# Final residual and output norm: block transposes on the vector engine into SBUF with an added projection, in place of tensor-engine transposes seeded into PSUM

A Trainium2 kernel in raw Bass, reviewed for correctness before it was run.

## The reference

~~~python
import jax, jax.numpy as jnp
from jax import lax
import numpy as np
D_MODEL = 1024
BATCH = 1
SEQ = 512
DEPTH = 1
GRID_W = 64
NA_WIDTH = D_MODEL // 2
NA_HEADS = 8
NA_HEAD_DIM = NA_WIDTH // NA_HEADS
WIN_ROWS_MAX = 8
WIN_COLS = 16
POOL_WIDTH = D_MODEL - NA_WIDTH
POOL_WINDOWS = (2, 4, 8, 16)
POOL_GROUPS = len(POOL_WINDOWS)
POOL_GROUP_DIM = POOL_WIDTH // POOL_GROUPS
MIX_WIDTH = NA_WIDTH + POOL_WIDTH
IN_WIDTH = 3 * NA_WIDTH + POOL_WIDTH
D_FF = -(-8 * D_MODEL // (3 * 256)) * 256
EPS = 1e-6
def rms_norm(x, g):
    xf = x.astype(jnp.float32)
    y = xf * lax.rsqrt(jnp.mean(xf * xf, axis=-1, keepdims=True) + EPS)
    return (y * g.astype(jnp.float32)).astype(x.dtype)
def neighbourhood_attention(q, k, v, rpb):
    B, T, H, Dh = q.shape
    rows = T // GRID_W
    wr = min(WIN_ROWS_MAX, rows)
    q = q.reshape(B, rows, GRID_W, H, Dh)
    k = k.reshape(B, rows, GRID_W, H, Dh)
    v = v.reshape(B, rows, GRID_W, H, Dh)
    row_start = jnp.clip(jnp.arange(rows) - wr // 2, 0, rows - wr)
    cols = jnp.arange(GRID_W)
    col_idx = jnp.clip(cols - WIN_COLS // 2, 0, GRID_W - WIN_COLS)[:, None] + jnp.arange(WIN_COLS)
    col_rel = col_idx - cols[:, None] + (WIN_COLS - 1)
    rpb_cols = rpb.astype(jnp.float32)[:, :, col_rel]
    scale = Dh ** -0.5
    def one_row(r):
        rs = row_start[r]
        kb = lax.dynamic_slice_in_dim(k, rs, wr, axis=1)
        vb = lax.dynamic_slice_in_dim(v, rs, wr, axis=1)
        kg = kb[:, :, col_idx]
        vg = vb[:, :, col_idx]
        qr = lax.dynamic_index_in_dim(q, r, axis=1, keepdims=False)
        row_rel = rs + jnp.arange(wr) - r + (WIN_ROWS_MAX - 1)
        bias = jnp.transpose(rpb_cols[:, row_rel], (0, 2, 1, 3))
        s = jnp.einsum('bqhd,bwqkhd->bhqwk', qr, kg,
                       preferred_element_type=jnp.float32) * scale + bias[None]
        p = jax.nn.softmax(s.reshape(B, H, GRID_W, wr * WIN_COLS), axis=-1)
        p = p.reshape(B, H, GRID_W, wr, WIN_COLS).astype(v.dtype)
        return jnp.einsum('bhqwk,bwqkhd->bqhd', p, vg)
    out = lax.map(one_row, jnp.arange(rows))
    return jnp.moveaxis(out, 0, 1).reshape(B, T, H * Dh)
def multiscale_pool(u, w_pool, pool_scale):
    B, T, C = u.shape
    uf = u.astype(jnp.float32)
    csum = jnp.concatenate([jnp.zeros((B, 1, C), jnp.float32), jnp.cumsum(uf, axis=1)], axis=1)
    t = jnp.arange(T)
    outs = []
    for g, w in enumerate(POOL_WINDOWS):
        sl = slice(g * POOL_GROUP_DIM, (g + 1) * POOL_GROUP_DIM)
        lo = jnp.clip(t - w // 2, 0, T)
        hi = jnp.clip(t + w // 2, 0, T)
        cg = csum[:, :, sl]
        mean = (cg[:, hi] - cg[:, lo]) / (hi - lo).astype(jnp.float32)[:, None]
        outs.append(mean - uf[:, :, sl])
    d = jnp.stack(outs, axis=2).astype(u.dtype)
    y = jnp.einsum('btgc,gcd->btgd', d, w_pool).reshape(B, T, C)
    return y * pool_scale
def first_inputs(seed: int = 0) -> dict:
    key = jax.random.key(seed)
    ks = jax.random.split(key, 14)
    f32 = jnp.float32
    nrm = lambda k, shape, fan_in: jax.random.normal(k, shape, f32) * fan_in ** -0.5
    gain = lambda k, shape: 1.0 + 0.02 * jax.random.normal(k, shape, f32)
    return {
        "x": jax.random.normal(ks[0], (BATCH, SEQ, D_MODEL), f32),
        "norm1_g": gain(ks[1], (DEPTH, D_MODEL)),
        "w_in": nrm(ks[2], (DEPTH, D_MODEL, IN_WIDTH), D_MODEL),
        "q_norm_g": gain(ks[3], (DEPTH, NA_HEAD_DIM)),
        "k_norm_g": gain(ks[4], (DEPTH, NA_HEAD_DIM)),
        "rpb": 0.1 * jax.random.normal(ks[5], (DEPTH, NA_HEADS, 2 * WIN_ROWS_MAX - 1, 2 * WIN_COLS - 1), f32),
        "w_pool": nrm(ks[6], (DEPTH, POOL_GROUPS, POOL_GROUP_DIM, POOL_GROUP_DIM), POOL_GROUP_DIM),
        "pool_scale": gain(ks[7], (DEPTH, POOL_WIDTH)),
        "w_out": nrm(ks[8], (DEPTH, MIX_WIDTH, D_MODEL), MIX_WIDTH),
        "norm2_g": gain(ks[9], (DEPTH, D_MODEL)),
        "w_gate": nrm(ks[10], (DEPTH, D_MODEL, D_FF), D_MODEL),
        "w_up": nrm(ks[11], (DEPTH, D_MODEL, D_FF), D_MODEL),
        "w_down": nrm(ks[12], (DEPTH, D_FF, D_MODEL), D_FF),
    }
def first_block(x, norm1_g, w_in, q_norm_g, k_norm_g, rpb, w_pool, pool_scale, w_out,
              norm2_g, w_gate, w_up, w_down):
    B, T, _ = x.shape
    for l in range(DEPTH):
        h = rms_norm(x, norm1_g[l])
        proj = h @ w_in[l]
        q = proj[..., :NA_WIDTH].reshape(B, T, NA_HEADS, NA_HEAD_DIM)
        k = proj[..., NA_WIDTH:2 * NA_WIDTH].reshape(B, T, NA_HEADS, NA_HEAD_DIM)
        v = proj[..., 2 * NA_WIDTH:3 * NA_WIDTH].reshape(B, T, NA_HEADS, NA_HEAD_DIM)
        u = proj[..., 3 * NA_WIDTH:]
        q = rms_norm(q, q_norm_g[l])
        k = rms_norm(k, k_norm_g[l])
        a = neighbourhood_attention(q, k, v, rpb[l])
        p = multiscale_pool(u, w_pool[l], pool_scale[l])
        x = x + jnp.concatenate([a, p], axis=-1) @ w_out[l]
        h2 = rms_norm(x, norm2_g[l])
        x = x + (jax.nn.silu(h2 @ w_gate[l]) * (h2 @ w_up[l])) @ w_down[l]
    return x
HEAD_DIM = 64
N_HEADS = 8
N_KV_HEADS = 2
GROUP = N_HEADS // N_KV_HEADS
WINDOW = 128
BLOCK = 128
ATTN_SCALE = HEAD_DIM ** -0.5
ATTN_WIDTH = N_HEADS * HEAD_DIM
KV_WIDTH = N_KV_HEADS * HEAD_DIM
CONV_GROUPS = 8
CONV_WIDTH = CONV_GROUPS * 64
CONV_K = 3
IN_WIDTH_2 = ATTN_WIDTH + 2 * KV_WIDTH + 3 * CONV_WIDTH + 2 * D_MODEL
D_FF_2 = 2816
FFN_CONV_K = 3
NORM_EPS = 1e-5
def rms_norm_2(x, g):
    xf = x.astype(jnp.float32)
    y = xf * lax.rsqrt(jnp.mean(xf * xf, axis=-1, keepdims=True) + NORM_EPS)
    return (y * g.astype(jnp.float32)).astype(x.dtype)
def causal_depthwise_conv(x, w):
    k_width, ch = w.shape
    return lax.conv_general_dilated(
        x, w[:, None, :].astype(x.dtype), window_strides=(1,), padding=((k_width - 1, 0),),
        dimension_numbers=("NWC", "WIO", "NWC"), feature_group_count=ch)
def sliding_window_attention(q, k, v, sinks):
    b, s, _ = q.shape
    nb = s // BLOCK
    q = q.reshape(b, nb, BLOCK, N_KV_HEADS, GROUP, HEAD_DIM)
    k = k.reshape(b, nb, BLOCK, N_KV_HEADS, HEAD_DIM)
    v = v.reshape(b, nb, BLOCK, N_KV_HEADS, HEAD_DIM)
    def with_prev(t):
        prev = jnp.pad(t, ((0, 0), (1, 0), (0, 0), (0, 0), (0, 0)))[:, :-1]
        return jnp.concatenate([prev, t], axis=2)
    kw, vw = with_prev(k), with_prev(v)
    scores = jnp.einsum("bnqhgd,bnkhd->bnhgqk", q, kw).astype(jnp.float32) * ATTN_SCALE
    qi = jnp.arange(BLOCK)[:, None]
    kj = jnp.arange(2 * BLOCK)[None, :]
    dist = qi + BLOCK - kj
    band = (dist >= 0) & (dist < WINDOW)
    real = (jnp.arange(nb)[:, None, None] > 0) | (kj[None] >= BLOCK)
    mask = band[None] & real
    scores = jnp.where(mask[None, :, None, None], scores, -jnp.inf)
    sink = jnp.broadcast_to(sinks.astype(jnp.float32).reshape(1, 1, N_KV_HEADS, GROUP, 1, 1),
                            scores.shape[:-1] + (1,))
    probs = jax.nn.softmax(jnp.concatenate([scores, sink], axis=-1), axis=-1)[..., :-1]
    out = jnp.einsum("bnhgqk,bnkhd->bnqhgd", probs.astype(v.dtype), vw)
    return out.reshape(b, s, ATTN_WIDTH)
def second_inputs(seed: int = 0) -> dict:
    key = jax.random.key(seed)
    ks = jax.random.split(key, 16)
    f32 = jnp.float32
    def nrm(k, shape, scale):
        return jax.random.normal(k, shape, f32) * scale
    return {
        "x": nrm(ks[0], (BATCH, SEQ, D_MODEL), 1.0),
        "mix_norm": 1.0 + nrm(ks[1], (DEPTH, D_MODEL), 0.02),
        "w_in": nrm(ks[2], (DEPTH, D_MODEL, IN_WIDTH_2), D_MODEL ** -0.5),
        "b_in": nrm(ks[3], (DEPTH, IN_WIDTH_2), 0.02),
        "sinks": nrm(ks[4], (DEPTH, N_HEADS), 0.5),
        "conv_w": nrm(ks[5], (DEPTH, CONV_K, CONV_WIDTH), CONV_K ** -0.5),
        "w_attn_branch": nrm(ks[6], (DEPTH, ATTN_WIDTH, D_MODEL), ATTN_WIDTH ** -0.5),
        "w_conv_branch": nrm(ks[7], (DEPTH, CONV_WIDTH, D_MODEL), CONV_WIDTH ** -0.5),
        "w_out": nrm(ks[8], (DEPTH, D_MODEL, D_MODEL), D_MODEL ** -0.5),
        "ffn_norm": 1.0 + nrm(ks[9], (DEPTH, D_MODEL), 0.02),
        "w_up": nrm(ks[10], (DEPTH, D_MODEL, 2 * D_FF_2), D_MODEL ** -0.5),
        "ffn_conv_w": nrm(ks[11], (DEPTH, FFN_CONV_K, 2 * D_FF_2), FFN_CONV_K ** -0.5),
        "w_down": nrm(ks[12], (DEPTH, D_FF_2, D_MODEL), D_FF_2 ** -0.5),
        "final_norm": 1.0 + nrm(ks[13], (D_MODEL,), 0.02),
    }
def second_block(x, mix_norm, w_in, b_in, sinks, conv_w, w_attn_branch, w_conv_branch, w_out,
              ffn_norm, w_up, ffn_conv_w, w_down, final_norm):
    h = x
    splits = np.cumsum([ATTN_WIDTH, KV_WIDTH, KV_WIDTH, CONV_WIDTH, CONV_WIDTH, CONV_WIDTH, D_MODEL])
    for l in range(DEPTH):
        xn = rms_norm_2(h, mix_norm[l])
        proj = jnp.einsum("bsd,dp->bsp", xn, w_in[l]) + b_in[l]
        q, k, v, cb, cc, cx, ga, gc = jnp.split(proj, splits, axis=-1)
        attn = sliding_window_attention(q, k, v, sinks[l])
        conv = cb * causal_depthwise_conv(cc * cx, conv_w[l])
        merged = (jax.nn.sigmoid(ga) * jnp.einsum("bsc,cd->bsd", attn, w_attn_branch[l])
                  + jax.nn.sigmoid(gc) * jnp.einsum("bsc,cd->bsd", conv, w_conv_branch[l]))
        h = h + jnp.einsum("bsd,de->bse", merged, w_out[l])
        hn = rms_norm_2(h, ffn_norm[l])
        up = causal_depthwise_conv(jnp.einsum("bsd,df->bsf", hn, w_up[l]), ffn_conv_w[l])
        gate, val = jnp.split(up, 2, axis=-1)
        h = h + jnp.einsum("bsf,fd->bsd", jax.nn.silu(gate) * val, w_down[l])
    return rms_norm_2(h, final_norm)
def setup_inputs(seed=0):
    out = dict(first_inputs(seed))
    for name, value in second_inputs(seed + 1).items():
        if name != "x":
            out[name + "_2"] = value
    return out
def reference(
    x, norm1_g, w_in, q_norm_g, k_norm_g, rpb, w_pool, pool_scale, w_out, norm2_g, w_gate, w_up,
    w_down, mix_norm_2, w_in_2, b_in_2, sinks_2, conv_w_2, w_attn_branch_2, w_conv_branch_2,
    w_out_2, ffn_norm_2, w_up_2, ffn_conv_w_2, w_down_2, final_norm_2,
):
    x = first_block(
        x, norm1_g, w_in, q_norm_g, k_norm_g, rpb, w_pool, pool_scale, w_out, norm2_g, w_gate,
        w_up, w_down,
    )
    return second_block(
        x, mix_norm_2, w_in_2, b_in_2, sinks_2, conv_w_2, w_attn_branch_2, w_conv_branch_2,
        w_out_2, ffn_norm_2, w_up_2, ffn_conv_w_2, w_down_2, final_norm_2,
    )
_drawn_inputs = setup_inputs
def setup_inputs(seed=0):
    import zlib
    import numpy as np
    out = dict(_drawn_inputs(seed))
    spreads = {}
    factors = {'norm1_g': 3.579,
     'q_norm_g': 8.0,
     'k_norm_g': 8.0,
     'rpb': 5.164,
     'pool_scale': 4.05,
     'norm2_g': 3.542,
     'mix_norm_2': 3.828,
     'b_in_2': 3.375,
     'sinks_2': 64.0,
     'ffn_norm_2': 23.24,
     'final_norm_2': 7.721}
    for name, (base, spread) in spreads.items():
        noise = np.random.default_rng([zlib.crc32(name.encode()), seed]).standard_normal(out[name].shape)
        drawn = base * np.exp(spread * noise) if base else spread * noise
        out[name] = __import__('jax').numpy.asarray(drawn.astype(out[name].dtype))
    for name, factor in factors.items():
        out[name] = (out[name] * factor).astype(out[name].dtype)
    return out
~~~

## The kernel before

This version passed the check below.

Parts that the change does not touch are left out, as marked.

~~~python
from contextlib import ExitStack
import concourse.bass as bass
from concourse import mybir
ALU = mybir.AluOpType
ACT = mybir.ActivationFunctionType
F32 = mybir.dt.float32
F32R = mybir.dt.float32r
AX_X = mybir.AxisListType.X
P = 128
MASKED = -1e30
def two_blocks(
    nc, x, norm1_g, w_in, q_norm_g, k_norm_g, rpb, w_pool, pool_scale, w_out, norm2_g, w_gate, w_up,
    w_down, mix_norm_2, w_in_2, b_in_2, sinks_2, conv_w_2, w_attn_branch_2, w_conv_branch_2,
    w_out_2, ffn_norm_2, w_up_2, ffn_conv_w_2, w_down_2, final_norm_2, out,
):
    T, D = x.shape[1], x.shape[2]
    KC = D // P
    NT = T // P
    F = w_gate.shape[2]
    FC = F // P
    assert (T, D, F, w_up_2.shape[2]) == (512, 1024, 2816, 2 * F)
    HALF = KC * P
    GROUPS = [(g, min(KC, FC - g)) for g in range(0, FC, KC)]
    HEADS, HD = 8, 64
    GRID = 64
    ROWS = T // GRID
    RB, CB = rpb.shape[2], rpb.shape[3]
    UNITS = 16
    QUARTERS = 4
    QC = KC // QUARTERS
# ... lines 31 to 33 left out
    FFN_PANELS = FC + len(GROUPS) * D // 256
# ... lines 35 to 38 left out
    PANELS = FFN2 + FFN_PANELS
    with ExitStack() as ctx:
        def sb(name, shape, dt=F32):
            return ctx.enter_context(nc.sbuf_tensor(name, shape, dt))
        def sem(name):
            return ctx.enter_context(nc.semaphore(name))
        ps = ctx.enter_context(nc.psum_tensor("ps", [P, 8, 512], F32))
# ... lines 46 to 84 left out
        V_ROWS = [0, 0, 0]
# ... lines 86 to 96 left out
        Q_ROW = V_ROWS[0]
        V_ROWS[0] += 2
        taps = ffn_conv_w_2[0].rearrange("t (r c) -> t r c", c=P)
        FR = 2 * FC
# ... lines 101 to 103 left out
        NV = sum(V_ROWS)
# ... lines 105 to 114 left out
        PAD = 8
        U = T + 2 * PAD
# ... lines 117 to 120 left out
        BR = 256
        BIAS_ROWS = [(c, 0, (ROWS - 1) * CB + 24) if c < 8 else (c, 8, (ROWS - 1) * CB + 23) for c in range(16)]
# ... lines 123 to 134 left out
        CZ = T + 4
# ... lines 136 to 196 left out
        pt_ready = sem("pt_ready")
        pv_done = sem("pv_done")
        heads_hi = sem("heads_hi")
        heads_ready = sem("heads_ready")
        pads_cleared = sem("pads_cleared")
        win_step = sem("win_step")
        pool_in = sem("pool_in")
        pool_mm = sem("pool_mm")
        pool_hi = sem("pool_hi")
        pool_ready = sem("pool_ready")
        in2_biased = sem("in2_biased")
        k2_ready = sem("k2_ready")
        cz_ready = sem("cz_ready")
        tap_act = sem("tap_act")
        tap_vec = sem("tap_vec")
        conv_gated = sem("conv_gated")
        conv_hi = sem("conv_hi")
        conv_ready = sem("conv_ready")
        gate_done = sem("gate_done")
        mix_step = sem("mix_step")
        merged_hi = sem("merged_hi")
        merged_ready = sem("merged_ready")
        f_tap_act = sem("f_tap_act")
        f_tap_vec = sem("f_tap_vec")
        f_silu = sem("f_silu")
        f_prod = sem("f_prod")
        f_hi = sem("f_hi")
        f_ready = sem("f_ready")
        gain_landed = sem("gain_landed")
        y_part = [sem(f"y_part{i}") for i in range(3)]
        y_squared = [sem(f"y_squared{i}") for i in range(3)]
        y_gained = sem("y_gained")
        y_biased = sem("y_biased")
        y_rooted = sem("y_rooted")
        y_inverted = sem("y_inverted")
        waits_passed = sem("waits_passed")
        y_vec = sem("y_vec")
        y_act = sem("y_act")
        out_landed = sem("out_landed")
        def chunk(t, k):
            return t[:, bass.ds(k * T, T)]
        WARM_FIRST, WARM_NEXT = 6, 4
        def first_cols(q, m):
            return slice(m * HALF + q * QC * P, m * HALF + (q + 1) * QC * P)
        def low_of(t):
            return t.bitcast(F32)
        def bank(n, m):
            return ps[:, (2 * (n % 2) if n >= 0 else 6) + m, :]
        def static(n):
            return isinstance(n, int)
        def ffn_plan(base):
            plan, n = [], base
            for f0, nf in GROUPS:
                plan.append((n, n + nf, f0, nf))
                n += nf + D // 256
            return plan
        def squares_before(r):
            return NT + KC * (r - 1) if r else 0
        SPAN = UNITS + 3
        def beside(first, count, units):
            steps = [(n, m, k) for n in range(first, first + count) for m in range(2)
# ... lines 258 to 261 left out
        QK = [("qk"[c % 2], c // 2) for c in range(8)]
        HALF_QK = len(QK) // 2
# ... lines 264 to 280 left out
        Q_TAKE_AT, K_TAKE_AT, SUMS_QK_AT, ROOTS_AT, INVERT_AT = 1, 3, 4, 5, 5
        SPREAD_AT, NORM_AT = {6: (4, 5), 8: (6, 7)}, {7: (4, 5), 9: (6, 7)}
        V_TURN_AT, V_TAKE_AT = {0: (0, 1), 7: (2, 3)}, 6
        V_COPY_AT = {1: (0, 1), 8: (2, 3)}
        SUMS_AT = {8: (0, (0,)), 9: (1, (0, 1)), 11: (2, (0,)), 12: (2, (1, 2)),
                   13: (3, (0,)), 14: (3, (1, 2)), 15: (3, (3,))}
        MEANS_AT, POOL_AT = {9: 0, 10: 1, 13: 2, 16: 3}, {10: 0, 11: 1, 14: 2, 17: 3}
        OUT1_AT = {13: 0, 14: 4, 15: 1, 16: 5, 17: 2, 18: 6}
        AFTER = 2
        BESIDE2 = beside(IN2 + 4, 5, SPAN) + [[] for _ in range(AFTER)]
        IN2_ORDER = (0, 1, 2, 3, 5, 7, 6, 8, 4)
        CONV_PART = {IN2 + 3: (0, 0), IN2 + 4: (1, 0), IN2 + 5: (2, 0),
                     IN2 + 6: (1, 1), IN2 + 7: (2, 1), IN2 + 8: (0, 1)}
        def ends(part):
            return [u for u, steps in enumerate(BESIDE2) for n, m, k in steps
                    if CONV_PART[n][0] == part and k == KC - 2]
        CX_END, CB_END = ends(2), [0, 0] + ends(0)
        CONV_AT = [(x + 1, x + 2, max(x + 3, y + 1), max(x + 3, y + 1) + 1) for x, y in zip(CX_END, CB_END)]
# ... lines 299 to 307 left out
        LAST = PANELS - D // 256
        def y_bank(t, half):
            return ps[:, 4 * (1 - half) + t, :]
        def y_half(half):
            return slice(512 * half, 512 * half + 512)
        Y_PARTS = ((0, slice(0, 512)), (1, slice(0, 256)), (1, slice(256, 512)))
# ... lines 314 to 332 left out
        def _(sp):
# ... lines 334 to 336 left out
            def load(n, s, srcs, chunks=KC):
                for m, src in enumerate(srcs):
                    if not static(n) or n >= 2:
                        sp.wait_ge(w_lo_ready, 2 * n + m - 3)
                    sp.dma_start(
                        w_stage[:, s, m * HALF:(m + 1) * HALF].rearrange("p (k c) -> p k c", c=P)[:, 0:chunks, :],
# ... lines 343 to 483 left out
        def _(act):
# ... lines 485 to 535 left out
            def qk_squares(c):
                act.wait_ge(evacuated, 2 * qk_panel(c) + qk_block(c) + 1)
                if c >= HALF_QK:
                    act.wait_ge(qk_spread, HALF_QK)
                act.activation(qk_scratch(c), qk_chunk(c), ACT.Square).then_inc(qk_squared, 1)
            act.wait_ge(eps_ready, 1)
            def qk_roots(half):
                act.wait_ge(qk_summed, HALF_QK * (half + 1))
                act.activation(qk_root[:, :], ps[:, 4, :], ACT.Sqrt, scale=qk_scale[:, 0:1],
                               bias=qk_scale[:, 1:2]).then_inc(qk_rooted, 1)
# ... lines 546 to 592 left out
            def update_norm(n0, r, gain):
                with act.Fori(0, 2) as i:
                    for j in range(2):
                        n = n0 + 2 * i + j
                        for e in range(2):
                            m = 4 * i + 2 * j + e
                            ahead(n, (n0 + j) % 2, [e])
                            wait_apart(evacuated, 2 * n + e + 1)
                            norm_chunk(r, m, e, gain)
            def ffn(base, r, second):
                done = FC if second else 0
                for gi, (n0, nd, f0, nf) in enumerate(ffn_plan(base)):
                    if gi == 0:
                        norm_root(r)
                    with act.Fori(0, nf // 2) as i:
                        for j in range(2):
# ... lines 609 to 612 left out
                            ahead(n, (n0 + j) % 2)
                            wait_apart(evacuated, 2 * n + 1)
                            if second:
                                c = f0 + j + 2 * i
                                act.activation(gate, f_in[:, j, 2:2 + T], ACT.Copy,
                                               scale=col("fconv2", c)).then_inc(f_tap_act, 1)
                                wait_apart(evacuated, 2 * n + 2)
                                act.activation(up, f_in[:, 2 + j, 2:2 + T], ACT.Copy,
                                               scale=col("fconv2", c + FC)).then_inc(f_tap_act, 1)
# ... lines 622 to 633 left out
            def add_bias(ap, n, m, b):
                act.wait_ge(evacuated, 2 * n + m + 1)
                act.activation(ap, ap, ACT.Identity, bias=col("b_in", b)).then_inc(in2_biased, 1)
            norm_root(2)
# ... lines 638 to 666 left out
                        part, half = CONV_PART[n]
                        if part == 2:
                            add_bias(cx[:, m, :], n, m, 14 + 2 * half + m)
            def gate_pair(m, behind=2, n=None):
                for e in range(2):
                    if n is not None:
                        ahead(n, (MIX2 + 1) % 2, [e])
                    wait_apart(evacuated, 2 * MIX2 + 4 * m + behind + 1 + e)
                    act.activation(gates[:, e, :], gates[:, e, :], ACT.Sigmoid,
                                   bias=col("b_in", 18 + KC * e + m)).then_inc(gate_done, 1)
            def merged_high(m):
                act.wait_ge(mix_step, 3 * m + 3)
                act.activation(chunk(g_hi, m), chunk(merged, m), ACT.Copy).then_inc(merged_hi, 1)
            ahead(MIX2, MIX2 % 2)
            gate_pair(0, 0)
            ahead(MIX2 + 1, (MIX2 + 1) % 2)
            with act.Fori(1, KC - 1) as i:
                ahead(MIX2 + 2 * i, MIX2 % 2)
                gate_pair(i, n=MIX2 + 1 + 2 * i)
            ahead(OUT2 - 2, OUT2 % 2)
            for m in range(KC - 1):
                merged_high(m)
            gate_pair(KC - 1)
            ahead(OUT2 - 1, (OUT2 - 1) % 2)
            merged_high(KC - 1)
            update_norm(OUT2, 3, "ffn")
            ffn(FFN2, 3, True)
            act.activation(rms_col[:, 0:1], eps[:, 1:2], ACT.Sqrt)
            def y_squares(part, t):
                half, c = Y_PARTS[part]
                act.wait_ge(y_part[part], t + 1)
                act.activation(y_out[:, t, y_half(half)][:, c], y_bank(t, half)[:, c], ACT.Square,
                               scale=float(D) ** -0.5, accum_out=y_sq[:, part, t:t + 1])\
                   .then_inc(y_squared[part], 1)
            ahead(LAST, LAST % 2)
            for t in range(NT - 1):
                y_squares(0, t)
            act.wait_ge(y_part[0], NT)
            for m in range(2):
                high_part(LAST + 3, (LAST + 1) % 2, m, LAST)
            y_squares(0, NT - 1)
            for t in range(NT):
                y_squares(1, t)
            for t in range(NT):
                y_squares(2, t)
                act.wait_ge(y_squared[2], t + 1)
                act.wait_ge(y_biased, NT + t + 1)
                act.activation(rms_col[:, t:t + 1], y_sq[:, 2, t:t + 1], ACT.Sqrt,
                               bias=y_bias[:, t:t + 1]).then_inc(y_rooted, 1)
                act.wait_ge(y_gained, t + 1)
                act.wait_ge(y_inverted, t + 1)
                act.activation(y_out[:, t, y_half(0)], y_out[:, t, y_half(0)], ACT.Copy, scale=rs_col[:, t:t + 1])\
                   .then_inc(y_act, 1)
            act.wait_ge(y_act, NT)
            act.dma_start(out[0, (NT - 1) * P:NT * P, y_half(0)], y_out[:, NT - 1, y_half(0)])\
               .then_inc(out_landed, 16)
        @block.vector
        def _(dve):
            def take_in(n, m, par, out):
                dve.wait_ge(mm_done, 2 * n + m + 1)
                dve.tensor_tensor(out, bank(par, m), rs[:, :], ALU.mult).then_inc(evacuated, 1)
            def add_squares(r, m, squares):
                dve.wait_ge(x_squared, squares_before(r) + m + 1)
                if not static(m) or m:
                    dve.wait_ge(sq_added, squares_before(r) + m)
                dve.wait_ge(sum_cleared, r)
                dve.tensor_tensor(sq_sum[:, :], sq_sum[:, :], squares, ALU.add).then_inc(sq_added, 1)
            def x_low(r, m, gain):
                dve.wait_ge(x_scaled, KC * r + m + 1)
# ... lines 736 to 756 left out
            for a in range(4):
                ins = dve.memset(head_rows[32 * a:32 * a + 2, HD:P], 1.0)
            ins.then_inc(head_rows_step, 1)
            dve.wait_ge(head_rows_step, 2)
            for a in range(4):
                dve.memset(head_rows[32 * a:32 * a + 1, HD:P], 0.0)
                ins = dve.memset(head_rows[32 * a:32 * a + 1, 0:HD], 1.0)
            ins.then_inc(head_rows_step, 1)
            dve.wait_ge(norm1_turned, 1)
            dve.tensor_copy(vec[:, 0:KC], ps[:, 5, 0:KC]).then_inc(norm1_ready, 1)
            def x_take(m):
                dve.wait_ge(x_turned, m + 1)
                dve.tensor_copy(chunk(xT, m), ps[:, m % 4, :]).then_inc(x_ready, 1)
            def x_low_of_bank(m):
                dve.wait_ge(x_scaled, m + 1)
# ... lines 772 to 784 left out
            def q_take(c):
                n, m = qk_panel(c), qk_block(c)
                dve.wait_ge(mm_done, 2 * n + m + 1)
                b = bank(n or -1, m)
                dve.tensor_tensor(inner_q(qk_chunk(c)), inner(b), inner(rs[:, :]), ALU.mult)
                dve.tensor_tensor(border_q(qk_chunk(c)), border(b), border(rs[:, :]),
                                  ALU.mult).then_inc(evacuated, 1)
            def k_take(c):
                take_in(qk_panel(c), qk_block(c), qk_panel(c), qk_chunk(c))
            def qk_invert(half):
                dve.wait_ge(qk_rooted, half + 1)
                dve.reciprocal(qk_root[:, :], qk_root[:, :]).then_inc(qk_inverted, 1)
            def qk_norm(c):
# ... lines 798 to 800 left out
            def v_take(n, m):
                if n == 5:
                    dve.wait_ge(v_turned, m + 1)
                dve.wait_ge(mm_done, 2 * n + m + 1)
                dve.tensor_tensor(v_t[:, m, 0:T].rearrange("p (j w c) -> p j w c", j=4, c=16),
                                  by_chunk(bank(n, m)), by_chunk(rs[:, :]), ALU.mult).then_inc(evacuated, 1)
            def v_copy(a):
                dve.wait_ge(v_turned, a + 1)
                dve.tensor_copy(v1[:, :, a * P:(a + 1) * P],
                                v_bank(a).rearrange("p (j c) -> p j c", j=4)).then_inc(v_ready, 1)
            def normalise(u, p):
# ... lines 812 to 814 left out
                if u >= UNITS:
                    dve.wait_ge(sink_done, u - UNITS + 1)
                    dve.tensor_tensor(exp_all[:, i, :], total, exp_sink[:, i, :], ALU.add).then_inc(sum_ready, 1)
                    dve.wait_ge(sum_ready, u - UNITS + 1)
                    total = exp_all[:, i, :]
                dve.reciprocal(inv_sum[:, i, :], total).then_inc(inv_ready, 1)
                dve.wait_ge(inv_ready, u + 1)
                for b in range(2):
                    q = probs(p, u)[:, b * 256:(b + 1) * 256]
                    ins = dve.tensor_scalar(q, q, inv_sum[:, i, b:b + 1], None, ALU.mult)
                ins.then_inc(probs_ready, 1)
            def negated_scores(u, p, tables, factor, bound):
                for i, table in enumerate(tables):
                    c = slice(i * 256, (i + 1) * 256)
                    ins = dve.tensor_tensor_reduce(
                        out=probs(p, u)[:, c], in0=ps[:, 4 + u % 2, c], in1=table, scale=-factor,
                        scalar=bound, op0=ALU.add, op1=ALU.min, accum_out=neg_max[:, u % 2, i:i + 1])
                ins.then_inc(scores_read, 1)
            for c in (0, 2):
                q_take(c)
# ... lines 835 to 845 left out
            def pool_sums(g, doublings):
                m = g % 2
                body = u_pad[:, m, PAD:PAD + T]
                if 0 in doublings:
# ... lines 850 to 852 left out
                    take_in(n, m, n, body)
                    dve.wait_ge(evacuated, 2 * n + m + 1)
                for k in doublings:
                    d = 1 << k
# ... lines 857 to 859 left out
                    dve.tensor_tensor(win[:, k % 2, 0:n_in - d], src[:, 0:n_in - d], src[:, d:n_in],
                                      ALU.add).then_inc(win_step, 1)
            def pool_means(g):
                m = g % 2
# ... lines 864 to 927 left out
            def update(n, e, par, m):
                dve.wait_ge(mm_done, 2 * n + e + 1)
                dve.tensor_tensor(chunk(xT, m), chunk(xT, m), bank(par, e), ALU.add).then_inc(evacuated, 1)
            def update_norm(n0, r, gain):
                with dve.Fori(0, 2) as i:
                    for j in range(2):
# ... lines 934 to 936 left out
                        for e in range(2):
                            dve.wait_ge(evacuated, 2 * n + e + 1)
                            norm_low(r, 4 * i + 2 * j + e, e, gain)
            def ffn(base, r, second):
                done = FC if second else 0
                norm_factor(r)
                for gi, (n0, nd, f0, nf) in enumerate(ffn_plan(base)):
                    with dve.Fori(0, nf // 2) as i:
                        for j in range(2):
# ... lines 946 to 950 left out
                            if second:
                                c = f0 + j + 2 * i
                                for tap in range(2):
                                    for e in range(2):
# ... lines 955 to 957 left out
                                        else:
                                            dve.wait_ge(evacuated, 2 * n + e + 1)
                                            dve.wait_ge(f_tap_act, 2 * (f - FC) + e + 1)
                                        dve.scalar_tensor_tensor(
# ... lines 962 to 965 left out
                            else:
                                dve.wait_ge(evacuated, 2 * n + 2)
                            t = f_cv if second else f_in
                            gate, up = t[:, j, 0:T], t[:, 2 + j, 0:T]
# ... lines 970 to 972 left out
                            dve.tensor_tensor(chunk(g_lo, 2 * i + j), up, low_of(chunk(g_hi, 2 * i + j)),
                                              ALU.subtract).then_inc(f_ready, 1)
                    if gi < len(GROUPS) - 1:
                        with dve.Fori(0, 2) as i:
# ... lines 977 to 998 left out
            def conv_stage(c, stage):
                m, y = c % 2, cy[:, c % 2, :]
                if stage == 0:
                    dve.wait_ge(in2_biased, 6 + c + 1)
                    dve.scalar_tensor_tensor(cz[:, m, 2:2 + T], cc[:, c, :], col("b_in", 10 + c), cx[:, m, :],
                                             ALU.add, ALU.mult).then_inc(cz_ready, 1)
                elif stage == 1:
                    dve.wait_ge(cz_ready, c + 1)
                    dve.wait_ge(tap_act, c + 1)
                    for tap in range(2):
                        if tap:
                            dve.wait_ge(tap_vec, 2 * c + 1)
                        dve.scalar_tensor_tensor(y, cz[:, m, 1 - tap:1 - tap + T], col("conv", 4 * (1 - tap) + c), y,
                                                 ALU.mult, ALU.add).then_inc(tap_vec, 1)
                elif stage == 2:
                    dve.wait_ge(tap_vec, 2 * c + 2)
                    dve.wait_ge(evacuated, 2 * (IN2 + (8 if c >= 2 else 3)) + m + 1)
                    dve.scalar_tensor_tensor(y, cb[:, c, :], col("b_in", 6 + c), y, ALU.add, ALU.mult)\
                       .then_inc(conv_gated, 1)
# ... lines 1018 to 1044 left out
            def take_branches(n, par):
                for e in range(2):
                    dve.wait_ge(mm_done, 2 * n + e + 1)
                    dve.tensor_copy(branch[:, e, :], bank(par, e)).then_inc(evacuated, 1)
            def take_gates(n, par):
                for e in range(2):
                    take_in(n, e, par, gates[:, e, :])
            def merge(m):
                for e in range(2):
                    dve.wait_ge(gate_done, 2 * m + e + 1)
                    dve.tensor_tensor(branch[:, e, :], branch[:, e, :], gates[:, e, :], ALU.mult).then_inc(mix_step, 1)
                dve.wait_ge(mix_step, 3 * m + 2)
                dve.tensor_tensor(chunk(merged, m), branch[:, 0, :], branch[:, 1, :], ALU.add).then_inc(mix_step, 1)
                dve.wait_ge(mix_step, 3 * m + 3)
            def merged_low(m):
                dve.wait_ge(merged_hi, m + 1)
                dve.tensor_tensor(chunk(g_lo, m), chunk(merged, m), low_of(chunk(g_hi, m)), ALU.subtract)\
                   .then_inc(merged_ready, 1)
            take_gates(MIX2, MIX2)
            for e in range(2):
                dve.wait_ge(gate_done, e + 1)
                dve.wait_ge(mm_done, 2 * (MIX2 + 1) + e + 1)
                dve.tensor_tensor(branch[:, e, :], bank(MIX2 + 1, e), gates[:, e, :], ALU.mult).then_inc(evacuated, 1)
            dve.wait_ge(evacuated, 2 * (MIX2 + 1) + 2)
            dve.tensor_tensor(chunk(merged, 0), branch[:, 0, :], branch[:, 1, :], ALU.add).then_inc(mix_step, 3)
            dve.wait_ge(mix_step, 3)
            with dve.Fori(1, KC - 1) as i:
                take_branches(MIX2 + 2 * i, MIX2)
                take_gates(MIX2 + 2 * i + 1, MIX2 + 1)
                merge(i)
            take_branches(OUT2 - 2, OUT2 - 2)
            for m in range(KC - 1):
                merged_low(m)
            take_gates(OUT2 - 1, OUT2 - 1)
            merge(KC - 1)
            merged_low(KC - 1)
            update_norm(OUT2, 3, "ffn")
            dve.memset(f_in[:, :, 0:2], 0.0).then_inc(pads_cleared, 1)
            dve.wait_ge(pads_cleared, 3)
            ffn(FFN2, 3, True)
            dve.wait_ge(gain_landed, 16)
            for t in range(NT):
                dve.wait_ge(y_squared[0], t + 1)
                dve.tensor_scalar(y_bias[:, t:t + 1], y_sq[:, 0, t:t + 1], eps[:, 1:2], None,
                                  ALU.add).then_inc(y_biased, 1)
                dve.tensor_tensor(y_out[:, t, y_half(0)], y_bank(t, 0), gain_row[:, y_half(0)],
                                  ALU.mult).then_inc(y_gained, 1)
            for t in range(NT):
                dve.wait_ge(y_squared[1], t + 1)
                dve.wait_ge(y_biased, t + 1)
                dve.tensor_tensor(y_bias[:, t:t + 1], y_bias[:, t:t + 1], y_sq[:, 1, t:t + 1],
                                  ALU.add).then_inc(y_biased, 1)
            for t in range(NT):
                dve.wait_ge(y_rooted, t + 1)
                dve.reciprocal(rs_col[:, t:t + 1], rms_col[:, t:t + 1]).then_inc(y_inverted, 1)
                dve.wait_ge(y_inverted, t + 1)
                dve.scalar_tensor_tensor(y_out[:, t, y_half(1)], y_bank(t, 1), rs_col[:, t:t + 1],
                                         gain_row[:, y_half(1)], ALU.mult, ALU.mult).then_inc(y_vec, 1)
        @block.tensor
        def _(pe):
            def step(par, blocks, k, operands, first, last, banks=None):
                for m in blocks:
                    x_hi, x_lo = operands(m, k)
                    w = slice(m * HALF + k * P, m * HALF + (k + 1) * P)
                    wh, wl = w_hi[:, par, w], w_lo[:, par, w]
                    for i, (a, b) in enumerate(((wh, x_hi), (wh, x_lo), (wl, x_hi))):
                        ins = pe.matmul(bank(par if banks is None else banks, m), a, b,
                                        start=first and i == 0, stop=last and i == 2)
                    if last:
                        ins.then_inc(mm_done, 1)
            def open_block(n, m):
                pe.wait_ge(w_lo_ready, 2 * n + m + 1)
                if not static(n) or n >= 2:
                    pe.wait_ge(evacuated, 2 * n + m - 3)
            def of(hi, lo):
                return lambda m, k: (hi[:, k * T:(k + 1) * T], lo[:, k * T:(k + 1) * T])
            H, G = of(h_hi, h_lo), of(g_hi, g_lo)
            def panel(n, par, operands, ready=None, base=0, order=range(KC)):
                order = list(order)
                for blocks in ([(0, 1)] if ready is not None else [(0,), (1,)]):
                    for m in blocks:
                        open_block(n, m)
                    for a, k in enumerate(order):
                        if ready is not None:
                            pe.wait_ge(ready, base + k + 1)
                        step(par % 2, blocks, k, operands, a == 0, a == len(order) - 1)
            def busy(count):
                for _ in range(count):
                    pe.matmul(ps[:, 4, 0:P], ones[:, :], ones[:, :], start=True, stop=True)
            def norm_sum(r):
                pe.wait_ge(sq_added, squares_before(r + 1))
                pe.matmul(ps[:, 4, :], ones[:, :], sq_sum[:, :], start=True, stop=True).then_inc(norm_summed, 1)
            pe.wait_ge(const_step, 3)
            busy(WARM_FIRST)
            pe.wait_ge(norm1_landed, 16)
            pe.transpose(ps[:, 5, 0:KC], vec_rows[0:KC, 0, :], ident[0:KC, 0:KC]).then_inc(norm1_turned, 1)
            def turn_x(m):
                if m >= 4:
                    pe.wait_ge(h_ready, m - 3)
                for t in range(NT):
                    if m % QC == 0 and t == 0:
                        pe.wait_ge(x_landed[m // QC], 16)
                    ins = pe.transpose(ps[:, m % 4, t * P:(t + 1) * P], x_in[:, t, m * P:(m + 1) * P], ident[:, :])
                ins.then_inc(x_turned, 1)
            for m in range(QC):
                turn_x(m)
            busy(WARM_NEXT)
            def qk_sums(half):
                for i, c in enumerate(HALF_QK * half + a for a in (0, 2, 1, 3)):
                    pe.wait_ge(qk_squared, HALF_QK * half + i + 1)
                    r = slice(32 * (c % 4), 32 * (c % 4) + 32)
                    pe.matmul(ps[r, 4, :], head_cols[:, :], qk_scratch(c), start=True, stop=True)                      .then_inc(qk_summed, 1)
            def spread(c):
                pe.wait_ge(qk_inverted, c // HALF_QK + 1)
                r = slice(32 * (c % 4), 32 * (c % 4) + 32)
                pe.matmul(qk_bank(c), head_rows[r, :], qk_root[r, :], start=True, stop=True).then_inc(qk_spread, 1)
            def turn_v(a):
                pe.wait_ge(evacuated, 2 * (2 if a < 2 else 5) + a % 2 + 1)
                if a == 0:
                    pe.wait_ge(qk_ready, HALF_QK)
                for j in range(4):
                    ins = pe.transpose(v_bank(a)[:, j * P:(j + 1) * P], v_t[:, a % 2, j * P:(j + 1) * P], ident[:, :])
                ins.then_inc(v_turned, 1)
            def block(n, m):
                open_block(n, m)
# ... lines 1170 to 1214 left out
            for tile, rows in enumerate(V_ROWS):
                ins = pe.transpose(ps[:, 5, at:at + rows], vec_rows[0:rows, tile, :], ident[0:rows, 0:rows])
                at += rows
            ins.then_inc(vec_turned, 1)
            pe.wait_ge(const_step, 4)
            qk_sums(0)
# ... lines 1221 to 1225 left out
            def turn_probs(u, p):
# ... lines 1227 to 1229 left out
                for j in range(4):
                    ins = pe.transpose(ps[:, 6, j * P:(j + 1) * P], probs(p, u)[:, j * P:(j + 1) * P], ident[:, :])
                ins.then_inc(probs_turned, 1)
            def score_pair(u, unit, queries, keys):
                for i in range(2):
                    for e in range(2):
# ... lines 1236 to 1240 left out
                        if i == 1:
                            ins.then_inc(scores_done, 1)
            def value_pair(u, unit, pt, value, keys):
                pe.wait_ge(pt_ready, u + 2)
# ... lines 1245 to 1247 left out
                for i, b in enumerate(bs):
                    seen = [(s, j) for s, j in enumerate(keys(b)) if j >= 0]
                    for s, j in seen:
                        for e in range(2):
# ... lines 1252 to 1255 left out
                            if (i, s) == (1, seen[-1][0]):
                                ins.then_inc(pv_done, 1)
            def beside_unit(steps):
                for n, m, k in steps:
# ... lines 1260 to 1280 left out
            def pool_matmul(u):
                if u in POOL_AT:
                    g = POOL_AT[u]
                    pe.wait_ge(pool_in, g + 1)
                    pe.matmul(ps[:, g, :], w_pool_sb[:, g, :], u_pad[:, g % 2, PAD:PAD + T], start=True,
                              stop=True).then_inc(pool_mm, 1)
            pe.wait_ge(qk_ready, 2)
            pe.wait_ge(pool_w_landed, 16)
# ... lines 1289 to 1363 left out
            for j in range(4):
                ins = pe.transpose(ps[:, 6, j * P:(j + 1) * P], v2_t[:, j * P:(j + 1) * P], ident[:, :])
            ins.then_inc(v_turned, 1)
            pe.wait_ge(k2_ready, 1)
            def keys_of2(r, h, b):
# ... lines 1369 to 1372 left out
                if u < UNITS:
                    pe.wait_ge(scores_read, g)
                    score_pair(g, unit2, lambda r, h, b: q2[r, h // 2, b * P:(b + 1) * P], keys_of2)
                if u == 2:
                    pe.wait_ge(v_ready, 5)
                if u >= 4:
                    value_pair(g - 4, unit2, pt2, lambda h, j: v2[:, j, h // 4 * HD:(h // 4 + 1) * HD],
                               lambda b: (b - 1, b))
                if 2 <= u < UNITS + 2:
                    turn_probs(g - 2, p2)
                beside_unit(BESIDE2[u])
                if 2 <= u < UNITS + 2:
                    turn_probs(g - 1, p2)
                beside_unit(BESIDE2[u + 1])
            def branches(n, par):
                for m in range(2):
                    if static(n):
                        pe.wait_ge((heads_ready, conv_ready)[m], (8, 4)[m])
                    open_block(n, m)
                    for k in range(4):
                        step(par % 2, [m], k, lambda m, k: G(m, 4 * m + k), k == 0, k == 3)
            panel(MIX2, MIX2, H)
            branches(MIX2 + 1, MIX2 + 1)
            with pe.Fori(1, KC) as i:
                branches(MIX2 + 2 * i, MIX2)
                panel(MIX2 + 2 * i + 1, MIX2 + 1, H)
            panel(OUT2, OUT2, G, merged_ready)
            panel(OUT2 + 1, OUT2 + 1, G)
            panels(OUT2, 2, G, first=1)
            ffn(FFN2, 3, FC)
            def turn_y(t, half):
                for k in range(4 * half, 4 * half + 4):
                    c = slice(k % 4 * P, (k % 4 + 1) * P)
                    pe.matmul(y_bank(t, half)[:, c], xT[:, k * T + t * P:k * T + (t + 1) * P], ident[:, :],
                              is_transpose=True, start=k == 4 * half, stop=False)
            def y_step(j, t, k, stop):
                o = y_bank(t, j // 2)[:, j % 2 * 256:j % 2 * 256 + 256].rearrange("p (m c) -> p m c", m=2)
                x_hi, x_lo = (g[:, k * T + t * P:k * T + (t + 1) * P] for g in (g_hi, g_lo))
                wh, wl = (w[:, (LAST + j) % 2, :].rearrange("p (m k c) -> p m k c", m=2, c=P)[:, :, k, :]
                          for w in (w_hi, w_lo))
                for i, (a, b) in enumerate(((x_hi, wh), (x_hi, wl), (x_lo, wh))):
                    ins = pe.matmul(o, a, b, start=False, stop=stop and i == 2, skip_group_check=j == 3)
                return ins
            NF = GROUPS[-1][1]
            F_DONE = FC + GROUPS[-1][0]
            for t in range(NT):
                turn_y(t, 0)
            for t in (2, 3, 0, 1):
                pe.wait_ge(evacuated, 2 * LAST - (2 if t >= 2 else 0))
                turn_y(t, 1)
            pe.wait_ge(w_lo_ready, 2 * LAST + 2)
            for k in range(NF):
                pe.wait_ge(f_ready, F_DONE + k + 1)
                for t in range(NT):
                    ins = y_step(0, t, k, False)
            ins.then_inc(mm_done, 2)
            for j in range(1, D // 256):
                pe.wait_ge(w_lo_ready, 2 * (LAST + j) + 2)
                for t in range(NT):
                    if j == 3:
                        pe.wait_ge(y_squared[1], t + 1)
                    for k in range(NF):
                        ins = y_step(j, t, k, j > 0 and k == NF - 1)
                    ins.then_inc(y_part[j - 1], 1)
_INS = ["x", "norm1_g", "w_in", "q_norm_g", "k_norm_g", "rpb", "w_pool", "pool_scale", "w_out", "norm2_g",
        "w_gate", "w_up", "w_down", "mix_norm_2", "w_in_2", "b_in_2", "sinks_2", "conv_w_2",
        "w_attn_branch_2", "w_conv_branch_2", "w_out_2", "ffn_norm_2", "w_up_2", "ffn_conv_w_2",
        "w_down_2", "final_norm_2"]
def kernel(**inputs):
    import numpy as np
    import concourse.bacc as bacc
    from concourse.bass_utils import run_bass_kernel_spmd
    nc = bacc.Bacc("TRN2", target_bir_lowering=False, num_devices=1)
    arrays, args = {}, []
    for name in _INS:
        a = np.ascontiguousarray(inputs[name])
        arrays["in_" + name] = a
        args.append(nc.dram_tensor("in_" + name, a.shape, mybir.dt.from_np(a.dtype), kind="ExternalInput").ap())
    shape = inputs["x"].shape
    args.append(nc.dram_tensor("out_0", shape, F32, kind="ExternalOutput").ap())
    two_blocks(nc, *args)
    r = run_bass_kernel_spmd(nc, [arrays], core_ids=[0])
    return r.results[0]["out_0"]
~~~

## The change

The last down projection used to start from the residual, which the tensor engine transposed into PSUM before accumulating. Now the vector engine turns `xT` into `y_out` with 32×32 block transposes while the tensor engine goes straight into the matmuls. Finished PSUM pieces are then added onto `y_out`. Panels LAST and LAST+1 are interleaved so that only the final feature chunk waits for the last `f_ready`. The scalar engine squares the summed values from SBUF into the scratch `sq`.

~~~diff
--- before.py
+++ after.py
@@ -223,8 +223,10 @@
         f_hi = sem("f_hi")
         f_ready = sem("f_ready")
         gain_landed = sem("gain_landed")
         y_part = [sem(f"y_part{i}") for i in range(3)]
+        y_turned = sem("y_turned")
+        y_added = [sem(f"y_added{i}") for i in range(3)]
         y_squared = [sem(f"y_squared{i}") for i in range(3)]
         y_gained = sem("y_gained")
         y_biased = sem("y_biased")
         y_rooted = sem("y_rooted")
@@ -693,10 +695,10 @@
             ffn(FFN2, 3, True)
             act.activation(rms_col[:, 0:1], eps[:, 1:2], ACT.Sqrt)
             def y_squares(part, t):
                 half, c = Y_PARTS[part]
-                act.wait_ge(y_part[part], t + 1)
-                act.activation(y_out[:, t, y_half(half)][:, c], y_bank(t, half)[:, c], ACT.Square,
+                act.wait_ge(y_added[part], t + 1)
+                act.activation(sq[:, half, c], y_out[:, t, y_half(half)][:, c], ACT.Square,
                                scale=float(D) ** -0.5, accum_out=y_sq[:, part, t:t + 1])\
                    .then_inc(y_squared[part], 1)
             ahead(LAST, LAST % 2)
             for t in range(NT - 1):
@@ -1081,26 +1083,56 @@
             update_norm(OUT2, 3, "ffn")
             dve.memset(f_in[:, :, 0:2], 0.0).then_inc(pads_cleared, 1)
             dve.wait_ge(pads_cleared, 3)
             ffn(FFN2, 3, True)
+            def turn_y(k0, k1):
+                for i in range(4):
+                    for j in range(4):
+                        for k in range(k0, k1, 4):
+                            n = min(4, k1 - k)
+                            features = xT[32 * i:32 * i + 32, k * T:(k + n) * T]\
+                                .rearrange("p (k t c) -> p k t c", k=n, c=P)[:, :, :, 32 * j:32 * j + 32]
+                            tokens = y_out[32 * j:32 * j + 32, :, k * P:(k + n) * P]\
+                                .rearrange("p t (k c) -> p k t c", k=n)[:, :, :, 32 * i:32 * i + 32]
+                            ins = dve.transpose(tokens, features)
+                ins.then_inc(y_turned, 1)
+            def add_y(part, t):
+                half, c = Y_PARTS[part]
+                dve.wait_ge(y_part[part], t + 1)
+                o = y_out[:, t, y_half(half)][:, c]
+                dve.tensor_tensor(o, o, y_bank(t, half)[:, c], ALU.add).then_inc(y_added[part], 1)
+            turn_y(0, 4)
+            turn_y(4, 6)
+            dve.wait_ge(y_turned, 2)
+            for t in range(2):
+                add_y(1, t)
+            turn_y(6, 8)
+            for t in range(NT):
+                add_y(0, t)
+            for t in range(2, NT):
+                add_y(1, t)
+            dve.wait_ge(y_turned, 3)
             dve.wait_ge(gain_landed, 16)
             for t in range(NT):
                 dve.wait_ge(y_squared[0], t + 1)
                 dve.tensor_scalar(y_bias[:, t:t + 1], y_sq[:, 0, t:t + 1], eps[:, 1:2], None,
                                   ALU.add).then_inc(y_biased, 1)
-                dve.tensor_tensor(y_out[:, t, y_half(0)], y_bank(t, 0), gain_row[:, y_half(0)],
+                dve.tensor_tensor(y_out[:, t, y_half(0)], y_out[:, t, y_half(0)], gain_row[:, y_half(0)],
                                   ALU.mult).then_inc(y_gained, 1)
             for t in range(NT):
                 dve.wait_ge(y_squared[1], t + 1)
                 dve.wait_ge(y_biased, t + 1)
                 dve.tensor_tensor(y_bias[:, t:t + 1], y_bias[:, t:t + 1], y_sq[:, 1, t:t + 1],
                                   ALU.add).then_inc(y_biased, 1)
+            add_y(2, 0)
             for t in range(NT):
                 dve.wait_ge(y_rooted, t + 1)
                 dve.reciprocal(rs_col[:, t:t + 1], rms_col[:, t:t + 1]).then_inc(y_inverted, 1)
                 dve.wait_ge(y_inverted, t + 1)
-                dve.scalar_tensor_tensor(y_out[:, t, y_half(1)], y_bank(t, 1), rs_col[:, t:t + 1],
+                dve.scalar_tensor_tensor(y_out[:, t, y_half(1)], y_out[:, t, y_half(1)], rs_col[:, t:t + 1],
                                          gain_row[:, y_half(1)], ALU.mult, ALU.mult).then_inc(y_vec, 1)
+                if t + 1 < NT:
+                    add_y(2, t + 1)
         @block.tensor
         def _(pe):
             def step(par, blocks, k, operands, first, last, banks=None):
                 for m in blocks:
@@ -1399,41 +1431,42 @@
             panel(OUT2, OUT2, G, merged_ready)
             panel(OUT2 + 1, OUT2 + 1, G)
             panels(OUT2, 2, G, first=1)
             ffn(FFN2, 3, FC)
-            def turn_y(t, half):
-                for k in range(4 * half, 4 * half + 4):
-                    c = slice(k % 4 * P, (k % 4 + 1) * P)
-                    pe.matmul(y_bank(t, half)[:, c], xT[:, k * T + t * P:k * T + (t + 1) * P], ident[:, :],
-                              is_transpose=True, start=k == 4 * half, stop=False)
-            def y_step(j, t, k, stop):
+            def y_step(j, t, k):
                 o = y_bank(t, j // 2)[:, j % 2 * 256:j % 2 * 256 + 256].rearrange("p (m c) -> p m c", m=2)
                 x_hi, x_lo = (g[:, k * T + t * P:k * T + (t + 1) * P] for g in (g_hi, g_lo))
                 wh, wl = (w[:, (LAST + j) % 2, :].rearrange("p (m k c) -> p m k c", m=2, c=P)[:, :, k, :]
                           for w in (w_hi, w_lo))
                 for i, (a, b) in enumerate(((x_hi, wh), (x_hi, wl), (x_lo, wh))):
-                    ins = pe.matmul(o, a, b, start=False, stop=stop and i == 2, skip_group_check=j == 3)
+                    ins = pe.matmul(o, a, b, start=j != 1 and k == 0 and i == 0,
+                                    stop=j > 0 and k == NF - 1 and i == 2)
                 return ins
             NF = GROUPS[-1][1]
             F_DONE = FC + GROUPS[-1][0]
-            for t in range(NT):
-                turn_y(t, 0)
-            for t in (2, 3, 0, 1):
-                pe.wait_ge(evacuated, 2 * LAST - (2 if t >= 2 else 0))
-                turn_y(t, 1)
-            pe.wait_ge(w_lo_ready, 2 * LAST + 2)
-            for k in range(NF):
-                pe.wait_ge(f_ready, F_DONE + k + 1)
+            for j in range(2):
+                pe.wait_ge(w_lo_ready, 2 * (LAST + j) + 2)
+                for k in range(NF - 1):
+                    pe.wait_ge(f_ready, F_DONE + k + 1)
+                    for t in range(NT):
+                        y_step(j, t, k)
+            pe.wait_ge(f_ready, F_DONE + NF)
+            for j in range(2):
                 for t in range(NT):
-                    ins = y_step(0, t, k, False)
-            ins.then_inc(mm_done, 2)
-            for j in range(1, D // 256):
+                    ins = y_step(j, t, NF - 1)
+                    if j == 1:
+                        ins.then_inc(y_part[0], 1)
+                if j == 0:
+                    ins.then_inc(mm_done, 2)
+            for j in range(2, D // 256):
                 pe.wait_ge(w_lo_ready, 2 * (LAST + j) + 2)
                 for t in range(NT):
-                    if j == 3:
-                        pe.wait_ge(y_squared[1], t + 1)
+                    if j == 2:
+                        pe.wait_ge(evacuated, 2 * LAST - (2 if t >= 2 else 0))
+                    else:
+                        pe.wait_ge(y_added[1], t + 1)
                     for k in range(NF):
-                        ins = y_step(j, t, k, j > 0 and k == NF - 1)
+                        ins = y_step(j, t, k)
                     ins.then_inc(y_part[j - 1], 1)
 _INS = ["x", "norm1_g", "w_in", "q_norm_g", "k_norm_g", "rpb", "w_pool", "pool_scale", "w_out", "norm2_g",
         "w_gate", "w_up", "w_down", "mix_norm_2", "w_in_2", "b_in_2", "sinks_2", "conv_w_2",
         "w_attn_branch_2", "w_conv_branch_2", "w_out_2", "ffn_norm_2", "w_up_2", "ffn_conv_w_2",
~~~

## The check

The check is the build for the chip, then a run in the instruction-level simulator with its race detector on. The run must end, and the outputs must be finite and agree with the reference within bounds. The ways it can end:

A. it passes
B. a data race: two accesses to the same memory (SBUF, PSUM or DRAM) that nothing orders, a PSUM bank conflict among them
C. a semaphore race: a wait that different increments can meet, or an increment or clear that is not ordered with a wait and can change what the wait sees
D. deadlock or hang: instructions wait on each other for ever, whether the build finds the cycle, the simulator stops, or the run times out
E. NaN or inf turns up in an output or on the way
F. wrong values: finite, but they differ from the reference by more than the check allows
G. a read of memory that was never written or still holds another tile's data, or an access out of bounds
H. the build refuses the kernel: no space, an operand or instruction that the hardware rules do not allow, or a check of the builder such as low-precision accumulation
I. the chip stops the program with an error

## The review, before the run

**Transpose indices.** `features` is `[32, n, 4, 32]` in the order (k, t, c), and `tokens` has the same order and shape. Block (i, j) puts `xT[32i+a, k*T+t*P+32j+b]` at `y_out[32j+b, t, k*P+32i+a]`, which is the required layout. The calls (0,4), (4,6) and (6,8) cover all eight chunks without overlap. The Trainium skill's VectorE page describes the transpose as independent 32×32 blocks, and these operands use 32 partitions at aligned starts. What remains is whether the builder accepts fp32 and three free dimensions.

**Reading `xT`.** Its last updates are the vector engine's own. They are covered by later `evacuated` waits inside the last FFN group.

**RAW on `y_out`.** `dve.wait_ge(y_turned, 2)` precedes parts 0 and 1, which are chunks 0–5. `dve.wait_ge(y_turned, 3)` precedes part 2, chunks 6–7. The gain multiply follows `y_squared[0]`, which follows `y_added[0]`. The last scaling follows `y_rooted`, which follows `y_squared[2]` and `y_added[2]`.

**Earlier use of `y_out`.** The first write now comes just after the vector engine's FFN. By then every gate/up matmul has been consumed. An alias with `xT` would break this, but the definition is hidden.

**PSUM accumulation.** In banks 4–7, j=0 starts on columns 0–255. That clears the written bits of the whole 2 KiB bank, as the PSUM page says. Panel j=1 with `start=False` therefore overwrites columns 256–511 at k=0 and accumulates afterwards. All j=0 matmuls for a bank precede the stop at j=1. In banks 0–3, j=2 starts and stops, and j=3 starts its own group. Dropping `skip_group_check` is therefore consistent.

**PSUM bank conflicts.**
- Part 0 is read after `y_part[0]`, when the tensor engine has finished with that bank.
- j=3 starts on bank t only after `pe.wait_ge(y_added[1], t + 1)`, so it cannot meet the read of part 1.
- j=2 keeps the old `evacuated` thresholds.

**Weights.** `mm_done` rises by 2 on the last j=0 matmul, so parity LAST%2 is free. `act.wait_ge(y_part[0], NT)` still guards panel LAST+3, because every j=1 matmul is done at NT=4. Panel LAST+1 is prepared after panel LAST−1, so waiting for it earlier makes no cycle.

**Deadlock.**
- The vector engine waits for part 1, t=0 and 1, before any part 0.
- Those need j=2, which needs panel LAST+2, which `ahead(LAST)` prepares before any square.
- Part 0 then releases three squares, and LAST+3 follows.
- `add_y(2, 0)` precedes the root loop, and each trip issues `add_y(2, t + 1)` before waiting on the next root.
- Each `y_added` semaphore reaches 4 in token order, and `f_ready` waits reach 38+6=44.

**Least trusted place.** `sq[:, 0, :]` is written by four scalar-engine squares, and `sq[:, 1, 0:256]` by four more. No wait on `y_squared` separates the writes of successive t. The earlier version gave each t its own dump. Nobody reads these values, and one in-order engine writes them. The last vector read of `sq` precedes the norm root. However, the kernel orders other same-engine reuse with semaphores: `head_rows_step` between memsets, and `mix_step` before `branch` is rewritten. If the race detector demands that ordering for write after write, these lines fail. The tensor engine's `busy` rewrites one bank unsynchronised, but that says little about the scalar engine.

**Numerics.** The transpose moves fp32 values, and only the order of addition changes.

A 57%, B 26%, C 1%, D 3%, E 1%, F 4%, G 1%, H 6%, I 1%.

Forecast: A

## The result

The version failed with a data race.

~~~text
RaceCondition: Single-core race (core 0)
WRITE(sq) without proper synchronization with prior op WRITE(sq) which is Activation instruction #603, but this WRITE is only synchronized with Activation instructions through #602.
Prior Instruction I-3045 : ACT Activation wait:S[y_added0]>=1 out=[dt.float32@sq_set:[[1024, 128], [1, 512]], dt.float32@y_sq_set:[[12, 128], [1, 1]]] in=[dt.float32@mid_set+4096:[[14400, 128], [1, 512]], 0, 0.03125, 0] func=ActivationFunctionType.Square  update:S[y_squared0]++1
Current Instruction I-3047 : ACT Activation wait:S[y_added0]>=2 out=[dt.float32@sq_set:[[1024, 128], [1, 512]], dt.float32@y_sq_set+1:[[12, 128], [1, 1]]] in=[dt.float32@mid_set+5120:[[14400, 128], [1, 512]], 0, 0.03125, 0] func=ActivationFunctionType.Square  update:S[y_squared0]++1
~~~

## The repair

A later version passed the same check. Against the failing version:

~~~diff
--- before.py
+++ after.py
@@ -691,18 +691,20 @@
             gate_pair(KC - 1)
             ahead(OUT2 - 1, (OUT2 - 1) % 2)
             merged_high(KC - 1)
             update_norm(OUT2, 3, "ffn")
             ffn(FFN2, 3, True)
             act.activation(rms_col[:, 0:1], eps[:, 1:2], ACT.Sqrt)
             def y_squares(part, t):
                 half, c = Y_PARTS[part]
                 act.wait_ge(y_added[part], t + 1)
+                if t:
+                    act.wait_ge(y_squared[part], t)
                 act.activation(sq[:, half, c], y_out[:, t, y_half(half)][:, c], ACT.Square,
                                scale=float(D) ** -0.5, accum_out=y_sq[:, part, t:t + 1])\
                    .then_inc(y_squared[part], 1)
             ahead(LAST, LAST % 2)
             for t in range(NT - 1):
                 y_squares(0, t)
             act.wait_ge(y_part[0], NT)
             for m in range(2):
                 high_part(LAST + 3, (LAST + 1) % 2, m, LAST)
~~~

## Why

**The fault.** The change moved the discarded output of the square from `y_out` to `sq`. The old line wrote `y_out[:, t, y_half(half)][:, c]`, so each token tile t had its own bytes. The new line writes `sq[:, half, c]`, which has no t in its index. Within a part, all four squares write the same bytes.

**What separates two squares.** In the failing version the one wait inside `y_squares` is `act.wait_ge(y_added[part], t + 1)`. That semaphore is raised by `add_y` on the vector engine. `add_y` waits on `y_part`, which the tensor engine raises. In parts 0 and 1, no printed step of that chain depends on an earlier square of the part having finished. The wait for t = 1 therefore says that its input is ready, and says nothing about the write of t = 0.

**How the message arises.**
- I-3045 waits for `y_added0` at 1 and writes 512 columns of `sq`, with its sum at offset 0 of `y_sq`. It is `y_squares(0, 0)`.
- I-3047 waits for `y_added0` at 2 and writes the same 512 columns, with its sum at `y_sq_set+1`. It is `y_squares(0, 1)`.
- The detector numbers the earlier write #603. The later one is known to be ordered only after scalar-engine instructions through #602. The previous square is thus just outside what any wait has covered.
- Both are WRITEs. The detector asks for a completion wait between them although one engine issues both in order.

**How far it reaches.** Part 0 uses `sq[:, 0, :]`, part 1 uses `sq[:, 1, 0:256]` and part 2 uses `sq[:, 1, 256:512]`, so the parts do not overlap each other.

- In part 0, t = 0 to 2 run with no wait on `y_squared` between them. Before t = 3 stand two `high_part` calls, whose body is left out, so that pair is open.
- In part 1 all four squares run back to back. The vector engine issues its part 1 adds before its first wait on `y_squared`, so those three pairs are unordered too. The printed message does not name them.
- In part 2 the loop already has `act.wait_ge(y_squared[2], t + 1)` after each square, so its writes were ordered.

**The repair.** The lines `if t:` and `act.wait_ge(y_squared[part], t)` remove the fault. Each square adds 1 to `y_squared[part]` on completion, so the value t is reached only when squares 0 to t−1 have finished. The first square needs no wait. The new wait adds no cycle, because it asks only for squares issued before it on the same engine.

This is a real ordering and not a suppression of the check, although no printed line reads the values it protects. For part 2 the new wait repeats one already there. The repair changes nothing else. The block transposes, the `add_y` order, the start and stop flags and the weight waits all stand in the passing version.

**What is not settled.** The evidence does not say whether the part 0 pair t = 2, 3 would have been reported alone. A separate scratch area per t would also remove the overlap (not run).

## On a chip

Probably only the checker objects: no printed line reads `sq` after these squares, and the sums that matter go to separate columns through `accum_out=y_sq[:, part, t:t + 1]`, so the order in which the scratch bytes land would not change the output. This rests on the code; no skill page measures two successive ScalarE writes to the same SBUF bytes, and no chip run is shown.

## The review in hindsight

The review found the exact place and mechanism, and said that if the detector "demands that ordering for write after write, these lines fail". It then chose A, giving B 26%.

The step that went wrong is the weight given to "Nobody reads these values, and one in-order engine writes them." That argues that the result is harmless, but the check includes a race detector, and two overlapping writes with no completion wait need no reader to be reported. The forecast leaned on issue order on the scalar engine counting as ordering.

The review had already cited the evidence against that. The vector engine writes `head_rows[32 * a:32 * a + 2, HD:P]` with 1.0, waits on `dve.wait_ge(head_rows_step, 2)`, and then rewrites `head_rows[32 * a:32 * a + 1, HD:P]` with 0.0. That is write after write on one in-order engine, with a semaphore wait between. The one precedent it cited the other way was `busy` on the tensor engine, which the review itself said "says little about the scalar engine".

The old output is a second sign: with t in the index the squares needed no such wait, and the change removed t without adding one.

## What to carry to other kernels

When an instruction's discarded main output is moved to a shared scratch, check that destination as strictly as a live one: list every write to it and, off the tensor engine, find the completion wait or explicit drain between each two that overlap. Under this race detector, issue order on the scalar engine does not order two writes, and a wait on the input's producer does not either unless the completion of the earlier write follows from that wait, directly or through other engines' waits. If an index such as the tile number disappears from a destination, look for a wait that covers the previous write's completion and, where the bytes are read, one that covers that read. That no one reads the bytes bears on harm on a chip, not on whether the check passes.
